# Prompt path: overlap of the last out-projection block with the FFN norm and transposes, and an early start of the first up-projection

A Trainium2 kernel in Tile, reviewed for correctness before it was run.

## The reference

~~~python
import math
import jax, jax.numpy as jnp
from jax import lax
import numpy as np
D_MODEL = 1024
BATCH = 1
SEQ = 512
DEPTH = 1
DEC_BATCH = 1
DEC_SEQ = 1024
PAST_LEN = 128
MIX_WIDTH = D_MODEL
HEAD_DIM = 64
N_HEADS = 8
N_KV = 2
GROUP = N_HEADS // N_KV
ATTN_WIDTH = N_HEADS * HEAD_DIM
CONV_CH = MIX_WIDTH - ATTN_WIDTH
CONV_K = 31
WINDOW = 128
BLOCK = 128
N_BUCKETS = 32
MAX_DISTANCE = 128
D_FF = 2816
FFN_CONV_K = 3
PROJ_WIDTH = ATTN_WIDTH + 2 * N_KV * HEAD_DIM + 2 * CONV_CH
EPS = 1e-6
NEG = -1e30
kernel_name = "hybrid_bidir_window_gqa_conformer_convffn"
def _rmsnorm(x, g):
    x32 = x.astype(jnp.float32)
    y = x32 * lax.rsqrt(jnp.mean(x32 * x32, axis=-1, keepdims=True) + EPS)
    return (y * g.astype(jnp.float32)).astype(x.dtype)
def _layernorm(x, g, b):
    x32 = x.astype(jnp.float32)
    mu = jnp.mean(x32, axis=-1, keepdims=True)
    xc = x32 - mu
    y = xc * lax.rsqrt(jnp.mean(xc * xc, axis=-1, keepdims=True) + EPS)
    return (y * g.astype(jnp.float32) + b.astype(jnp.float32)).astype(x.dtype)
def _dwconv(x, w, b):
    k = w.shape[0]
    pad = (k - 1) // 2
    y = lax.conv_general_dilated(
        x, w[:, None, :].astype(x.dtype), window_strides=(1,), padding=[(pad, pad)],
        dimension_numbers=("NWC", "WIO", "NWC"), feature_group_count=x.shape[-1])
    return y + b.astype(x.dtype)
def _t5_buckets(rel):
    nb = N_BUCKETS // 2
    ret = (rel > 0).astype(jnp.int32) * nb
    n = jnp.abs(rel)
    max_exact = nb // 2
    nf = jnp.maximum(n, 1).astype(jnp.float32)
    large = max_exact + (jnp.log(nf / max_exact) / math.log(MAX_DISTANCE / max_exact)
                         * (nb - max_exact)).astype(jnp.int32)
    large = jnp.minimum(large, nb - 1)
    return ret + jnp.where(n < max_exact, n, large)
def _band_bias(rel_bias):
    qi = jnp.arange(BLOCK, dtype=jnp.int32)[:, None]
    kj = jnp.arange(3 * BLOCK, dtype=jnp.int32)[None, :] - BLOCK
    rel = kj - qi
    vals = rel_bias.astype(jnp.float32)[_t5_buckets(rel)]
    vals = jnp.transpose(vals, (2, 0, 1)).reshape(N_KV, GROUP, BLOCK, 3 * BLOCK)
    band = jnp.abs(rel) <= WINDOW
    return vals, band
def _band_blocks(t, nb):
    b = t.shape[0]
    tp = jnp.pad(t, ((0, 0), (BLOCK, BLOCK), (0, 0), (0, 0))).reshape(b, nb + 2, BLOCK, N_KV, HEAD_DIM)
    return jnp.concatenate([tp[:, :-2], tp[:, 1:-1], tp[:, 2:]], axis=2)
def _window_attn(q, k, v, bias, band, sink):
    b, s, _ = q.shape
    nb = s // BLOCK
    qb = q.reshape(b, nb, BLOCK, N_KV, GROUP, HEAD_DIM)
    kb = _band_blocks(k.reshape(b, s, N_KV, HEAD_DIM), nb)
    vb = _band_blocks(v.reshape(b, s, N_KV, HEAD_DIM), nb)
    kpos = jnp.arange(nb)[:, None] * BLOCK + jnp.arange(3 * BLOCK)[None, :] - BLOCK
    kvalid = (kpos >= 0) & (kpos < s)
    mask = band[None] & kvalid[:, None, :]
    sc = jnp.einsum("bnqhgd,bnkhd->bnhgqk", qb, kb,
                    preferred_element_type=jnp.float32) * (HEAD_DIM ** -0.5)
    sc = sc + bias[None, None]
    sc = jnp.where(mask[None, :, None, None], sc, NEG)
    sk = sink.astype(jnp.float32).reshape(N_KV, GROUP, 1, 1)
    m = jnp.maximum(jnp.max(sc, axis=-1, keepdims=True), sk)
    p = jnp.exp(sc - m)
    denom = jnp.sum(p, axis=-1, keepdims=True) + jnp.exp(sk - m)
    p = (p / denom).astype(v.dtype)
    o = jnp.einsum("bnhgqk,bnkhd->bnqhgd", p, vb)
    return o.reshape(b, s, ATTN_WIDTH)
def _trunk(x, bias, band, norm_attn_g, w_in, attn_sink, conv_dw_w, conv_dw_b, conv_ln_g,
           conv_ln_b, w_out, norm_ffn_g, w_up, ffn_dw_w, ffn_dw_b, w_down, norm_final_g):
    kv_w = N_KV * HEAD_DIM
    for l in range(DEPTH):
        h = _rmsnorm(x, norm_attn_g[l])
        z = h @ w_in[l]
        q = z[..., :ATTN_WIDTH]
        k = z[..., ATTN_WIDTH:ATTN_WIDTH + kv_w]
        v = z[..., ATTN_WIDTH + kv_w:ATTN_WIDTH + 2 * kv_w]
        c0 = ATTN_WIDTH + 2 * kv_w
        ca = z[..., c0:c0 + CONV_CH]
        cb = z[..., c0 + CONV_CH:]
        a_out = _window_attn(q, k, v, bias, band, attn_sink[l])
        c = ca * jax.nn.sigmoid(cb)
        c = _dwconv(c, conv_dw_w[l], conv_dw_b[l])
        c = jax.nn.silu(_layernorm(c, conv_ln_g[l], conv_ln_b[l]))
        x = x + jnp.concatenate([a_out, c], axis=-1) @ w_out[l]
        h = _rmsnorm(x, norm_ffn_g[l])
        u = _dwconv(h @ w_up[l], ffn_dw_w[l], ffn_dw_b[l])
        x = x + (jax.nn.silu(u[..., :D_FF]) * u[..., D_FF:]) @ w_down[l]
    return _rmsnorm(x, norm_final_g)
def setup_inputs(seed: int = 0) -> dict:
    key = jax.random.key(seed)
    ks = jax.random.split(key, 20)
    f32 = jnp.float32
    nrm = lambda k, shape, scale: jax.random.normal(k, shape, f32) * scale
    return {
        "x_prompt": nrm(ks[0], (BATCH, SEQ, D_MODEL), 1.0),
        "x_sample": nrm(ks[1], (DEC_BATCH, DEC_SEQ, D_MODEL), 1.0),
        "rel_bias": nrm(ks[2], (N_BUCKETS, N_HEADS), 0.5),
        "norm_attn_g": 1.0 + nrm(ks[3], (DEPTH, D_MODEL), 0.02),
        "w_in": nrm(ks[4], (DEPTH, D_MODEL, PROJ_WIDTH), D_MODEL ** -0.5),
        "attn_sink": nrm(ks[5], (DEPTH, N_HEADS), 0.5),
        "conv_dw_w": nrm(ks[6], (DEPTH, CONV_K, CONV_CH), CONV_K ** -0.5),
        "conv_dw_b": nrm(ks[7], (DEPTH, CONV_CH), 0.02),
        "conv_ln_g": 1.0 + nrm(ks[8], (DEPTH, CONV_CH), 0.02),
        "conv_ln_b": nrm(ks[9], (DEPTH, CONV_CH), 0.02),
        "w_out": nrm(ks[10], (DEPTH, MIX_WIDTH, D_MODEL), MIX_WIDTH ** -0.5),
        "norm_ffn_g": 1.0 + nrm(ks[11], (DEPTH, D_MODEL), 0.02),
        "w_up": nrm(ks[12], (DEPTH, D_MODEL, 2 * D_FF), D_MODEL ** -0.5),
        "ffn_dw_w": nrm(ks[13], (DEPTH, FFN_CONV_K, 2 * D_FF), FFN_CONV_K ** -0.5),
        "ffn_dw_b": nrm(ks[14], (DEPTH, 2 * D_FF), 0.02),
        "w_down": nrm(ks[15], (DEPTH, D_FF, D_MODEL), D_FF ** -0.5),
        "norm_final_g": 1.0 + nrm(ks[16], (D_MODEL,), 0.02),
    }
def reference(x_prompt, x_sample, rel_bias, norm_attn_g, w_in, attn_sink, conv_dw_w, conv_dw_b,
              conv_ln_g, conv_ln_b, w_out, norm_ffn_g, w_up, ffn_dw_w, ffn_dw_b, w_down,
              norm_final_g):
    bias, band = _band_bias(rel_bias)
    y_prompt = _trunk(x_prompt, bias, band, norm_attn_g, w_in, attn_sink, conv_dw_w, conv_dw_b,
                      conv_ln_g, conv_ln_b, w_out, norm_ffn_g, w_up, ffn_dw_w, ffn_dw_b, w_down,
                      norm_final_g)
    y_sample = _trunk(x_sample, bias, band, norm_attn_g, w_in, attn_sink, conv_dw_w, conv_dw_b,
                      conv_ln_g, conv_ln_b, w_out, norm_ffn_g, w_up, ffn_dw_w, ffn_dw_b, w_down,
                      norm_final_g)
    return (y_prompt, y_sample)
_drawn_inputs = setup_inputs
def setup_inputs(seed=0):
    import zlib
    import numpy as np
    out = dict(_drawn_inputs(seed))
    spreads = {}
    factors = {'norm_attn_g': 5.847,
     'attn_sink': 8.0,
     'conv_dw_b': 13.579,
     'conv_ln_g': 20.672,
     'conv_ln_b': 20.55,
     'norm_ffn_g': 10.892,
     'ffn_dw_b': 11.234,
     'norm_final_g': 23.557}
    for name, (base, spread) in spreads.items():
        noise = np.random.default_rng([zlib.crc32(name.encode()), seed]).standard_normal(out[name].shape)
        drawn = base * np.exp(spread * noise) if base else spread * noise
        out[name] = __import__('jax').numpy.asarray(drawn.astype(out[name].dtype))
    for name, factor in factors.items():
        out[name] = (out[name] * factor).astype(out[name].dtype)
    return out
~~~

## The kernel before

This version passed the check below.

Parts that the change does not touch are left out, as marked.

~~~python
from collections import deque
from contextlib import ExitStack
import concourse.bass as bass
import concourse.tile as tile
from concourse import mybir
from concourse._compat import with_exitstack
from concourse.masks import make_identity
F32 = mybir.dt.float32
F32R = mybir.dt.float32r
BF16 = mybir.dt.bfloat16
AF = mybir.ActivationFunctionType
ALU = mybir.AluOpType
P = 128
D = 1024
KC = D // P
NT = 512
HD = 64
NH = 8
NKV = 2
GRP = NH // NKV
ATT = NH * HD
CCH = 512
CK = 31
PAD = CK // 2
FF = 2816
NJ = FF // P
EPS = 1e-6
NEG = -1e30
QSCALE = HD ** -0.5
COL_K = ATT
COL_V = ATT + NKV * HD
COL_CA = ATT + 2 * NKV * HD
COL_CB = COL_CA + CCH
RA, RB, RBO, RD, RN, RE = 1.2, 0.8, 2.5, 0.55, 0.8, 0.9
CA, CB = 0.9, 0.4
CLO, CD = 0.6, 0.65
NOFF = 4
LOFF = (6, 5, 5)
LEADIN = 8
PH = 544
SCB, SCD = "aapa", "aaap"
WOP, WOA, DW, DW2 = 1, 5, 2, 4
NE = 2
YN = 2
OB = "cbu"
NW = 16
BL = 9
SA, N2, SA2 = 4, 99, 4
KL, WN = 16, 7
LN = 3
ROWS = (1, 1, 1, 1)
LK = 1
AHEAD = (1, 1, 1, 2, 2)
XQ, H2, LATE2 = (1, 5), 2, (4,)
SUM_AT = (4, 6, 8, 10, 12, 14, 16, 18)
XP, HZ = (1, 3, 3, 6), 3
LZ = 6
AP = 1
class Slots:
# ... lines 60 to 64 left out
    def tile(self, shape, dt=F32, nbytes=4, among=None):
# ... lines 66 to 75 left out
        return Held(self, slot, (self.pool(slot[0]) if callable(self.pool) else self.pool).tile([P] + list(shape), dt, tag=slot[0], name=f"{slot[0]}_{self.n}", bufs=1))
# ... lines 77 to 84 left out
def tile_hybrid_encoder(ctx: ExitStack, tc: tile.TileContext, xs, rel_bias, norm_attn_g, w_in,
# ... lines 86 to 88 left out
    cst = ctx.enter_context(tc.tile_pool(name="cst", bufs=1))
    sml = ctx.enter_context(tc.tile_pool(name="sml", bufs=1))
    big = ctx.enter_context(tc.tile_pool(name="big", bufs=1))
    dr = ctx.enter_context(tc.tile_pool(name="dr", bufs=1, space=bass.MemoryType.DRAM))
    ps_guards = [tc.tile_pool(name=f"ps{i}", bufs=1, space=bass.MemoryType.PSUM) for i in range(4)]
# ... lines 94 to 99 left out
    def sm(n):
        return sb.tile([n])
    def bank(job):
        return banks.tile([NT], among=use[job])
    GR = [dict(g=0, nN=1, nb=4, x=xs[0], o=outs[0], T=512), dict(g=1, nN=2, nb=8, x=xs[1], o=outs[1], T=1024)]
    xT = [laid["xpT"], laid["xsT"][0], laid["xsT"][1]]
    nhalf = cst.tile([P, 4], F32, name="nhalf")
    warm = cst.tile([P, 4], F32, name="warm")
    sinkb = cst.tile([P, NH], F32, name="sinkb")
    nsink = cst.tile([P, NH], F32, name="nsink")
    ident = cst.tile([P, P], F32, name="ident")
    vecs = cst.tile([P, 96], F32, name="vecs")
    nc.scalar.dma_start(vecs[:, :72], laid["vecs"])
    nc.gpsimd.memset(nhalf[:], -0.5)
    make_identity(nc, ident)
    def rstd_of(ss, n, out):
        nc.gpsimd.tensor_scalar(out, ss, 1.0 / n, EPS, op0=ALU.mult, op1=ALU.add)
        nc.gpsimd.tensor_tensor(out, out, nhalf[:, :out.shape[1]], op=ALU.pow)
    def load_x(G, tt):
        x = sb.tile([D])
        nc.sync.dma_start(x[:], G["x"][tt * P:(tt + 1) * P, :])
        return x
    def chunk_raw(src, i):
        raw = sb.tile([KC, P])
        nc.sync.dma_start(raw[:].rearrange("p k c -> p (k c)"), src[i])
        return raw
    def split(raw, dve=False):
        shape = list(raw.t.shape[1:])
        hi, lo = sb.tile(shape, F32R), sb.tile(shape, F32R)
# ... lines 129 to 157 left out
    def load_xT(nt):
        n = 1 if nt == 0 else 2
        for k in range(0, KC, n):
            x = sb.tile([n, NT])
# ... lines 162 to 175 left out
    PIECES = ((0, 1), (1, 1), (2, 2), (4, 2), (6, 2))
    def load_first(i, queue):
        k0, n = PIECES[i]
        first_w.append(sb.tile([n, 2 * P]))
# ... lines 180 to 202 left out
    def square_sum(x, ss, k):
        junk = sb.tile([D], BF16, 2)
# ... lines 205 to 209 left out
    def spread(rs, job):
        wide_rs = sb.tile([4, P])
# ... lines 212 to 218 left out
    def transposed(xn, g, h):
        for kc in range(KC):
# ... lines 221 to 223 left out
            hi, lo = sb.tile([NT], F32R), sb.tile([NT], F32R)
# ... lines 225 to 262 left out
    qsd = [dr.tile([4, P, NH, P], F32, name=f"qsd{i}") for i in range(3)]
    vsd = dr.tile([P, 2, NKV, 4, P], F32, name="vsd")
    ksd = dr.tile([HD, NKV, 2, 1024], F32, name="ksd")
    catd = dr.tile([8, P, 2, 4 * P], F32, name="catd")
    cvd = dr.tile([P, 8, 4, 2, P // 2], F32, name="cvd")
    rs2 = cst.tile([P, 12], F32, name="rs2")
    convs, late, kept = deque(), deque(), {}
    def taps(queue, src, w, ntap, noff, first):
        cost = 0.13 + NT / 960.0
        off = list(range(ntap - noff, ntap))
        pacc = sb.tile([NT])
        def offload(k):
# ... lines 275 to 277 left out
            else:
                pr = sb.tile([NT])
# ... lines 280 to 305 left out
    def late_items(c, cp):
# ... lines 307 to 311 left out
        for k, n in ((0, ns), (1, no)):
            d = sb.tile([NT + 64], among="dq")
# ... lines 314 to 325 left out
    def evac(kind, c, nt, src):
        g, n = (0, 0) if nt == 0 else (1, nt - 1)
        rb = rbs[nt]
        T = GR[g]["T"]
        cols = slice(n * NT, (n + 1) * NT)
        if kind == "cb":
            t = sb.tile([NT])
# ... lines 333 to 335 left out
        elif kind == "ca":
            if g == 0:
                cp = sb.tile([T + 64])
# ... lines 339 to 341 left out
            elif n == 0:
                cp = cpads[g, c] = sb.tile([2, PH])
# ... lines 344 to 355 left out
        elif kind == "q":
            hi, lo = sb.tile([NT], F32R), sb.tile([NT], F32R)
            f = sb.tile([NT])
# ... lines 359 to 366 left out
        elif kind == "k":
            hi, lo = sb.tile([NT], F32R), sb.tile([NT], F32R)
# ... lines 369 to 371 left out
            for kv in range(NKV):
                if g == 0:
                    kt[0, kv] = [sb.tile([T], F32R) for _ in range(2)]
# ... lines 375 to 381 left out
        else:
            vs = sb.tile([NT])
# ... lines 384 to 388 left out
            vs = [sb.tile([4, P], F32R) for _ in range(NKV)]
            heads = [slice(kv * HD, (kv + 1) * HD) for kv in range(NKV)]
            whole = sb.tile([4, P])
# ... lines 392 to 405 left out
    def raw_h1(nt, kc):
        t, m = xq.pop((nt, kc))
        x, hi, lo = t[:, m, :], sb.tile([NT], F32R), sb.tile([NT], F32R)
        nc.scalar.activation(hi[:], x, AF.Identity, scale=gA[:, kc:kc + 1])
        nc.vector.scalar_tensor_tensor(lo[:], x, gA[:, kc:kc + 1], hi[:].bitcast(F32), op0=ALU.mult, op1=ALU.subtract)
        h1.setdefault(nt, []).append((hi, lo))
    def first_pieces():
        ws[0], ws[1] = [(Halves([]), Halves([])) for _ in range(2)]
        for (k0, n), w in zip(PIECES, first_w):
            hi, lo = sb.tile([n, 2 * P], F32R), sb.tile([n, 2 * P], F32R)
            for kc in range(k0, k0 + n):
                raw_h1(0, kc)
                if kc == k0:
                    nc.scalar.copy(hi[:], w[:])
                    nc.gpsimd.tensor_tensor(lo[:], w[:], hi[:].bitcast(F32), op=ALU.subtract)
            for c in range(2):
                for full, part in zip(ws[c], (hi, lo)):
                    full.parts += [(Cut(part, c), k) for k in range(n)]
            yield k0, n
    def row_scale(nt):
        ss, rs = sm(4), sm(4)
        for tt in range(4):
            square_sum(xq.pop((nt, "row", tt)), ss[:, tt:tt + 1], tt)
        rstd_of(ss[:], D, rs[:])
        pt = spread(rs, "turn")
        rbs[nt] = sb.tile([NT])
        nc.scalar.copy(rbs[nt][:], pt[:])
    def step(i, nt):
        kind, c, col = order[i]
        pp = bank("step")
        proj(pp[:], ws[i], h1[nt])
        landed(i, nt, pp)
    def landed(i, nt, pp):
        kind, c, col = order[i]
        evac(kind, c, nt, pp[:])
        if kind == "ca" and nt != 1:
            g = min(nt, 1)
            (convs, late)[g].append((conv_items, late_items)[g](c, cpads.pop((g, c))))
        tick()
    def beside(nt, kc, first=False):
        hi, lo = h1[nt][kc]
        for L, R in ((0, hi), (0, lo), (1, hi)):
            for c in range(2):
                nc.tensor.matmul(pps[nt, c][:], ws[c][L][:, kc, :], R[:], start=(kc == 0 and L == 0 and R is hi),
                                 stop=(kc == KC - 1 and L == 1))
    pps = {(0, c): bank("step") for c in range(2)}
    for k0, n in first_pieces():
        for kc in range(k0, k0 + n):
            beside(0, kc)
    first_w.clear()
    cvw = cst.tile([P, 128], F32, name="cvw")
    fw = cst.tile([P, 192], F32, name="fw")
    nc.sync.dma_start(cvw[:, :CK * 4], laid["cvw"])
    drawn(load_xT(2))
    want_raw(2)
    nc.sync.dma_start(fw[:, :132], laid["fw"])
    nc.sync.dma_start(sinkb[:], attn_sink[0].partition_broadcast(P))
    row_scale(0)
    nc.vector.tensor_scalar_mul(cvw[:, :CK * 4], cvw[:, :CK * 4], 0.5)
    csum = cst.tile([P, 64], F32, name="csum")
# ... lines 466 to 468 left out
    drawn(load_rows(1))
    for kc in range(KC):
        raw_h1(1, kc)
    def constants():
# ... lines 473 to 477 left out
    def bias_to_dram():
        oh = sb.tile([NT])
        nc.sync.dma_start(oh[:33, :], onehot)
        rb = cst.tile([33, NH], F32, name="rb")
        nc.sync.dma_start(rb[:32, :], rel_bias)
        nc.vector.memset(rb[32:33, :], NEG)
        pbk = bank("step")
        nc.tensor.matmul(pbk[:NH, :], rb[:33, :], oh[:33, :], start=True, stop=True)
        bv = sb.tile([NT])
        nc.scalar.copy(bv[:NH, :], pbk[:NH, :])
        bvd = dr.tile([NH, NT], F32, name="bvd")
        nc.sync.dma_start(bvd[:], bv[:NH, :])
        d = dr.tile([P, NH, NT], F32, name="bbd")
# ... lines 491 to 493 left out
    def load_bias(n):
        b0 = bbd[:]
        for h in range(0, NH, n):
            bt = sb.tile([n, 3 * P])
            nc.sync.dma_start(bt[:], bass.AP(b0.tensor, b0.offset + h * NT + P - 1, [[NH * NT - 1, P], [NT, n], [1, 3 * P]]))
            bias.extend((bt, e) for e in range(n))
    pace.update(rate=RA, conv=CA, late=0)
    NALL = 4
    for nt in range(3):
        if nt:
            pps.update({(nt, c): bank("step") for c in range(2)})
            for kc in range(KC):
                beside(nt, kc)
        if nt == 1:
            for kc in range(KC):
                raw_h1(2, kc)
            want_w(2)
# ... lines 511 to 533 left out
    rbs.pop(0)
    blocks = [(G, b) for G in GR for b in range(G["nb"])]
    NB = len(blocks)
    qt, cats, units = {}, {}, {}
    def load_q(u):
        if u < 2 * NB and u not in qt:
            q = sb.tile([GRP, P], F32R)
# ... lines 541 to 547 left out
    def scores(u):
# ... lines 549 to 553 left out
        kts = window(i)
        k0, nk = kts[0] * P, len(kts) * P
        off = (kts[0] - b + 1) * P
        q = qt.pop(u)
        negm, den = sm(GRP), sm(GRP)
        pr = []
        for j in range(GRP):
            h = kv * GRP + j
            sc = bank("attn")
            for L in range(2):
                nc.tensor.matmul(sc[:, :nk], q[:, j, :], kt[G["g"], kv][L][:, k0:k0 + nk],
                                 start=(L == 0), stop=(L == 1))
            p = sb.tile([3 * P + 1])
            nc.gpsimd.tensor_copy(p[:, nk:nk + 1], nsink[:, h:h + 1])
            nc.vector.tensor_tensor_reduce(
                out=p[:, :nk], in0=sc[:, :nk], in1=bias[h][0][:, bias[h][1], off:off + nk], scale=-1.0,
                scalar=nsink[:, h:h + 1], op0=ALU.add, op1=ALU.min, accum_out=negm[:, j:j + 1])
            pr.append(p)
            del sc
            if j == 1:
                yield 0.0
        for j in range(GRP):
            nc.scalar.activation(pr[j][:, :nk + 1], pr[j][:, :nk + 1], AF.Exp, scale=-1.0, bias=negm[:, j:j + 1],
                                 accum_out=den[:, j:j + 1])
        nc.vector.reciprocal(den[:], den[:])
        for j in range(GRP):
            eng = (SCB if G["g"] == 0 else SCD)[j]
            if eng == "a":
                nc.scalar.activation(pr[j][:, :nk], pr[j][:, :nk], AF.Identity, scale=den[:, j:j + 1])
            else:
                (nc.vector if eng == "v" else nc.gpsimd).tensor_scalar_mul(pr[j][:, :nk], pr[j][:, :nk], den[:, j:j + 1])
        units[u] = pr
        yield 0.0
    def cat_of(i, part):
        if (i, part) not in cats:
            cats[i, part] = (sb.tile([4, P], F32R), sb.tile([4, P], F32R))
        return cats[i, part]
    def values(u):
# ... lines 592 to 598 left out
        def turn(n):
            pt = bank("attn")
            for j in range(GRP):
                nc.tensor.transpose(pt[:, j * P:(j + 1) * P], pr[j][:, n * P:(n + 1) * P], ident[:])
            hi, lo = sb.tile([NT], F32R), sb.tile([NT], F32R)
            nc.scalar.copy(hi[:], pt[:])
            nc.vector.tensor_tensor(lo[:], pt[:], hi[:].bitcast(F32), op=ALU.subtract)
            ht.append((hi, lo))
        turn(0)
        yield 0.0
        turn(1)
        po = bank("attn")
        for n, k in enumerate(kts):
            yield 0.0
            hi, lo = ht[n]
            v = vt[nt0 + k // 4][kv][:, k % 4, :]
            nc.tensor.matmul(po[:], v, hi[:], start=(n == 0), stop=False)
            nc.tensor.matmul(po[:], v, lo[:], start=False, stop=(n == len(kts) - 1))
            ht[n] = hi = lo = None
            if n + 2 < len(kts):
                turn(n + 2)
        rows = slice(kv * HD, (kv + 1) * HD)
        rest = slice((1 - kv) * HD, (2 - kv) * HD)
        c, d = sb.tile([NT]), sb.tile([NT])
        nc.scalar.copy(c[rows, :], po[rest, :])
        nc.scalar.copy(cat[0][rows, :, :], po[rows, :].rearrange("p (j t) -> p j t", t=P))
        nc.vector.tensor_tensor(d[rows, :], po[rows, :], cat[0][rows, :, :].bitcast(F32).rearrange("p j t -> p (j t)"),
                                op=ALU.subtract)
        nc.gpsimd.tensor_tensor(cat[1][rows, :, :].rearrange("p j t -> p (j t)"), d[rows, :], c[rows, :], op=ALU.add)
        if kv == 1 and G["g"] == 1:
            cats.pop((i, 0))
# ... lines 630 to 632 left out
    def attention(u0, u1, then={}):
        yield from scores(u0)
        for u in range(u0, u1):
            if u + 1 < u1:
                yield from scores(u + 1)
            yield from values(u)
            if u in then:
                yield from then[u]
    def load_cat(i):
        cats[i, 0] = (sb.tile([4, P], F32R), sb.tile([4, P], F32R))
        for L in range(2):
            nc.sync.dma_start(cats[i, 0][L][:].bitcast(F32), catd[blocks[i][1], :, L, :].rearrange("p (j t) -> p j t", t=P))
    def conv_norm(i):
# ... lines 646 to 651 left out
        else:
            held = sb.tile([4, P])
# ... lines 654 to 657 left out
            yield 0.0
        pt = bank("norm")
        for c in range(4):
            nc.tensor.transpose(pt[:, c * P:(c + 1) * P], cv[c], ident[:])
        if G["g"] == 0 and b == G["nb"] - 1:
            kept.clear()
        held = None
        st, mv, rs = sm(6), sm(2), sm(1)
        nc.vector.bn_stats(st[:], pt[:])
        nc.vector.bn_aggr(mv[:], st[:])
        rstd_of(mv[:, 1:2], 1.0, rs[:])
        xh = sb.tile([CCH])
        nc.vector.tensor_scalar(xh[:], pt[:], mv[:, 0:1], rs[:], op0=ALU.subtract, op1=ALU.mult)
        del pt
        for _ in range(YN):
            yield 0.0
        p2 = bank("norm")
        for c in range(4):
            nc.tensor.transpose(p2[:, c * P:(c + 1) * P], xh[:, c * P:(c + 1) * P], ident[:])
        y, t = sb.tile([4, P]), sb.tile([4, P])
        for c in range(4):
            o, n = y[:, c, :], p2[:, c * P:(c + 1) * P]
            if G["g"] == 1:
                o, n = o.rearrange("p (k h) -> p h k", h=2), n.rearrange("p (h k) -> p h k", h=2)
            nc.scalar.activation(o, n, AF.Identity, scale=lng[:, c:c + 1], bias=lnb[:, c:c + 1])
        nc.scalar.activation(t[:], y[:], AF.Tanh)
        nc.vector.scalar_tensor_tensor(t[:], t[:], 1.0, y[:], op0=ALU.add, op1=ALU.mult)
        nc.scalar.copy(cat[0][:], t[:])
        nc.vector.tensor_tensor(cat[1][:], t[:], cat[0][:].bitcast(F32), op=ALU.subtract)
        yield 0.0
    xr, x1, wo = {}, {}, {}
    x1d = [dr.tile([P, D], F32, name=f"x1d{i}") for i in range(12)]
    def out_half(i, n):
        G, b = blocks[i]
        if i not in xr:
            xr[i] = load_x(G, b)
        x = xr[i]
        po = bank("out")
        s = slice(n * NT, (n + 1) * NT)
        for kc in range(KC):
            wh, wl = wo[kc, n]
            ch, cl = (t[:, kc % 4, :] for t in cats[i, kc // 4])
            nc.tensor.matmul(po[:], ch, wh[:], start=(kc == 0), stop=False)
            nc.tensor.matmul(po[:], ch, wl[:], start=False, stop=False)
            nc.tensor.matmul(po[:], cl, wh[:], start=False, stop=(kc == KC - 1))
            if kc % 2 == 1 and kc < KC - 1:
                yield 0.0
        nc.vector.tensor_tensor(x[:, s], po[:], x[:, s], op=ALU.add)
        if n == 1:
            x1[i] = x
            nc.sync.dma_start(x1d[i][:], x[:])
            ss = sm(1)
            junk = sb.tile([D], BF16, 2)
            nc.scalar.activation(junk[:], x[:], AF.Square, accum_out=ss[:])
            rstd_of(ss[:], D, rs2[:, i:i + 1])
            cats.pop((i, 0)), cats.pop((i, 1))
            xr.pop(i)
        yield 0.0
    wor = {}
    def load_wo(kc, n):
        raw = wor[kc, n] = sb.tile([NT])
        nc.sync.dma_start(raw[:], laid["w_out"][n, :, kc, :])
    def load_wo_pair(kc, n):
        both = sb.tile([2, NT])
        nc.sync.dma_start(both[:], laid["w_out"][n, :, kc:kc + 2, :])
        for m in range(2):
            wor[kc + m, n] = Part(both, m)
    def split_wo(kc, n, dve=False):
        raw = wor.pop((kc, n))
        hi, lo = wo[kc, n] = sb.tile([NT], F32R), sb.tile([NT], F32R)
        nc.scalar.copy(hi[:], raw[:])
        (nc.vector if dve else nc.gpsimd).tensor_tensor(lo[:], raw[:], hi[:].bitcast(F32), op=ALU.subtract)
    def load_kv():
        for kv in range(NKV):
            kt[1, kv] = [sb.tile([1024], F32R) for _ in range(2)]
            for L in range(2):
                nc.sync.dma_start(kt[1, kv][L][0:HD, :].bitcast(F32), ksd[:, kv, L, :])
        for n in range(2):
            vt[1 + n] = [sb.tile([4, P], F32R) for _ in range(NKV)]
            for kv in range(NKV):
                nc.sync.dma_start(vt[1 + n][kv][:].bitcast(F32), vsd[:, n, kv])
    def double_keys():
        for kv in range(NKV):
            for L in range(2):
                nc.gpsimd.tensor_copy(kt[1, kv][L][HD:P, :], kt[1, kv][L][0:HD, :].bitcast(F32))
                yield
    h2 = {}
    def make_h2(g, n):
        ts = []
        for i in range(n * 4, n * 4 + 4):
            k = i if g == 0 else 4 + i
            a = sb.tile([D])
            nc.vector.tensor_scalar_mul(a[:], x1.pop(k)[:], rs2[:, k:k + 1])
            ts.append(a)
        h2[g, n] = []
        yield from transposed(ts, gF, h2[g, n])
    use.update(step="b", turn="a", attn="au", norm="au", out="u", gate="b")
    ready = set()
    def normed(i):
        yield from conv_norm(i)
        ready.add(i)
    def prompt_attention():
        yield from attention(0, 8, {u: normed(u - 4) for u in range(4, 8)})
        for kv in range(NKV):
            kt.pop((0, kv))
        vt.pop(0)
    def prompt_out():
        for n in range(2):
            for kc in range(KC):
                if (kc, n) not in wor:
                    load_wo(kc, n)
            yield 0.0
            for kc in range(KC):
                split_wo(kc, n, kc % 2 < DW)
                if kc % 2 == 1:
                    yield 0.0
            for i in range(4):
                if n == 0 and i == 3:
                    for kc in range(WOP):
                        load_wo(kc, 1)
                while i not in ready:
                    yield 0.0
                yield from out_half(i, n)
            wo.clear()
        bias.clear()
        load_bias(1)
        yield from make_h2(0, 0)
    side.append(prompt_attention())
    pace.update(rate=RB, conv=CB, late=0)
    for i in range(npr, nch):
        want_raw(i + 2)
        want_w(i + 1)
        if i == nch - 1:
            for kc in range(0, 4, 2):
                load_wo_pair(kc, 0)
        for nt in range(1, 3):
            step(i, nt)
        ws.pop(i)
    h1.clear()
    rbs.clear()
    use.update(attn="a", norm="b", turn="ubc")
    for i in range(4):
        xr[i] = load_x(*blocks[i])
    load_kv()
    units_of_sample = attention(8, 24)
    out = deque([prompt_out()])
    n, doubling = 0, double_keys()
    while out:
        if side:
            for _ in range(AP):
                if side:
                    advance(side)
            if not side:
                pace.update(late=CLO)
        advance(out)
        n += 1
        if n > 7:
            next(doubling, None)
        if n > 18 and n % (SA if n < N2 else SA2) == 0:
            next(units_of_sample)
    drain(convs)
    seq = [(GR[0], j) for j in range(NJ)]
    upr, upw, dnr, dnw, pus = {}, {}, {}, {}, {}
    def want_up_raw(k, half):
        if k < len(seq):
            upr[k, half] = chunk_raw(laid["w_up"], half * NJ + seq[k][1])
    def want_up(k, half):
        if k < len(seq):
            upw[k, half] = split(upr.pop((k, half)))
    def up_mm(k, half, n):
        if (k, half, n) not in pus:
            pus[k, half, n] = bank("up")
            proj(pus[k, half, n][:], upw[k, half], h2[seq[k][0]["g"], n])
            tick()
    def up_half(k, half):
        G, j = seq[k]
        g, nN = G["g"], G["nN"]
        for n in range(nN):
            up_mm(k, half, n)
        upw.pop((k, half))
        pu = [pus.pop((k, half, n)) for n in range(nN)]
        f = half * NJ + j
        w = lambda t: fw[:, t * 44 + f:t * 44 + f + 1]
        us = []
        def tap(u, c0, c1, src, t):
            nc.vector.scalar_tensor_tensor(u[:, c0:c1], src, w(t), u[:, c0:c1], op0=ALU.mult, op1=ALU.add)
        for n in range(nN):
            u = sb.tile([NT])
            nc.scalar.activation(u[:], pu[n][:], AF.Identity, scale=w(1), bias=fb[:, f:f + 1])
            tap(u, 1, NT, pu[n][:, 0:NT - 1], 0)
            if n > 0:
                tap(u, 0, 1, pu[n - 1][:, NT - 1:NT], 0)
            tap(u, 0, NT - 1, pu[n][:, 1:NT], 2)
            if n < nN - 1:
                tap(u, NT - 1, NT, pu[n + 1][:, 0:1], 2)
            us.append(u)
        return us
    NPAIR, HT = NJ // 2, NT // 2
    gap = {key: dr.tile([P, NPAIR, len(key), HT], F32, name="gap" + "".join(map(str, key)))
           for key in ((1, 8), (2, 4), (7, 5), (6, 3))}
    def gate(k, a, b):
        t, pt = sb.tile([2, HT]), bank("gate")
        nc.scalar.activation(pt[:], a[:], AF.Tanh, scale=0.5)
        nc.vector.scalar_tensor_tensor(pt[:], pt[:], 1.0, a[:], op0=ALU.add, op1=ALU.mult)
        nc.vector.tensor_tensor(t[:].rearrange("p h t -> p (h t)"), pt[:], b[:], op=ALU.mult)
        del pt
        nc.sync.dma_start(gap[((1, 8), (2, 4))[k % 2]][:, k // 2], t[:])
    def sums_of(p):
        e, t, x, y = (sb.tile([2, HT]) for _ in range(4))
# ... lines 867 to 871 left out
        yield
        eng.tensor_tensor(x[:, 0, :], e[:, 0, :], e[:, 1, :], op=ALU.subtract)
        nc.sync.dma_start(gap[7, 5][:, p], x[:])
        yield
        eng.tensor_tensor(y[:, 0, :], x[:, 1, :], e[:, 0, :], op=ALU.subtract)
        yield
        eng.tensor_tensor(y[:, 1, :], t[:, 0, :], y[:, 0, :], op=ALU.subtract)
        nc.sync.dma_start(gap[6, 3][:, p], y[:])
    def ffn_step(k):
        want_up_raw(k + 1, 1)
        ug = up_half(k, 0)
        want_up(k + 1, 0)
        uv = up_half(k, 1)
        want_up_raw(k + 2, 0)
        want_up(k + 1, 1)
        gate(k, ug[0], uv[0])
    use.update(norm="au", turn="a")
    for half in range(2):
        want_up_raw(0, half)
    for half in range(2):
        want_up(0, half)
    want_up_raw(1, 0)
    at = [0]
    fit = set()
    def fitted(i):
        yield from conv_norm(i)
        fit.add(i)
    def tail():
        for kc in range(KC):
            split_wo(kc, 0, kc % 4 < DW2)
            yield 0.0
        use.update(norm="c")
        load_cat(4)
        yield from fitted(4)
        load_cat(5)
        yield from fitted(5)
    def sample():
        beside = tail()
        for _ in units_of_sample:
            yield 0.0
            if at[0] >= KL and not wor and not wo:
                for kc in range(0, KC, 2):
                    load_wo_pair(kc, 0)
            elif wo or wor and not late and not mid:
                next(beside, None)
        kt.clear(), vt.clear(), qt.clear(), bias.clear()
        drain(late)
        yield from beside
        for kc in range(KC):
            load_wo(kc, 1)
        use.update(norm="a")
        pace.update(rate=RN)
        for kc in range(KC):
            split_wo(kc, 1, kc % 4 < DW2)
            yield 0.0
    pace.update(rate=RD, late=0)
    for k in range(NJ):
        at[0] = k
        if k == LK:
            pace.update(late=CD)
        if k == 0:
            side.append(sample())
        ffn_step(k)
    h2.clear()
    use.update(out=OB, turn="u")
    pace.update(rate=RE)
    W2 = 2 * NT
    L, R = slice(0, NT), slice(NT, W2)
    def add(out, a, b, eng=None):
        (eng or nc.vector).tensor_tensor(out, a, b, op=ALU.add)
    def sub(out, a, b, eng=None):
        (eng or nc.vector).tensor_tensor(out, a, b, op=ALU.subtract)
    def split_of(src, dve=False, joint=False):
        if joint and any(f[0][0] == "q" for f in sb.free):
            both = sb.tile([2, NT], F32R, among="q")
            hi, lo = Part(both, 0), Part(both, 1)
        else:
            hi, lo = sb.tile([NT], F32R), sb.tile([NT], F32R)
# ... lines 950 to 952 left out
    gFb = sb.tile([D])
    nc.sync.dma_start(gFb[:], norm_ffn_g[0].partition_broadcast(P))
    A, rows = {}, {}
    def scaled(i):
        t, b = divmod(i - 4, 4)
        x = rows[t, b] = sb.tile([D])
        for s in (R, L) if i >= NB - 2 else (slice(0, D),):
            nc.vector.scalar_tensor_tensor(x[:, s], x1[i][:, s], rs2[:, i:i + 1], gFb[:, s], op0=ALU.mult, op1=ALU.mult)
        x1.pop(i)
    turn_raw, sums = {}, {}
    def turn_block(t, c, ap):
        n, c = divmod(c, 4)
        for b in range(4):
            nc.tensor.transpose(ap[:, b * P:(b + 1) * P], rows[t, b][:, n * NT + c * P:n * NT + (c + 1) * P], ident[:])
    def parts_of(i, c, src, eng, joint=False):
        both = sb.tile([2, NT], F32R, among="q") if joint else None
        hi, lo = A[i, c] = (Part(both, 0), Part(both, 1)) if joint else (sb.tile([NT], F32R), sb.tile([NT], F32R))
        nc.scalar.copy(hi[:], src)
        sub(lo[:], src, hi[:].bitcast(F32), eng)
    def turned(i, get):
        for c in range(4):
            held, ap = get()
            turn_block(0, 4 * (i - 1) + c, ap)
            raw = turn_raw[i, c] = sb.tile([NT])
# ... lines 977 to 980 left out
        if i == 2:
            for b in range(4):
                rows.pop((0, b))
    def turned_second(get):
        for c in range(4):
# ... lines 986 to 991 left out
            if c % 2 == 0:
                both = sb.tile([2, NT], among="q")
            s3, s2 = sums[c] = sb.tile([NT]), Part(both, c % 2)
# ... lines 995 to 1001 left out
        for b in range(4):
            rows.pop((1, b))
    def sum_left(c):
        raw = turn_raw[1, c]
# ... lines 1006 to 1015 left out
    def old_bank():
        b = bank("turn")
        return b, b[:]
    uraw, third_sum, ops, done = {}, {}, {}, set()
    raws = Slots(big, {})
    def reserve(n):
        for slot in [s for s in sb.free if s[0][0] == "q"][:n]:
            sb.free.remove(slot)
            raws.free.append(slot)
    def load_up(j, half):
        if j < NJ:
            r = uraw[j, half] = raws.tile([KC, P])
            nc.sync.dma_start(r[:].rearrange("p k c -> p (k c)"), laid["w_up"][half * NJ + j])
    def block_up(j, half, k):
        return uraw[j, half][:, 4 * k:4 * k + 4, :].rearrange("p k c -> p (k c)")
    def sums_up(j):
        if j < NJ:
            g0, g1, v0, v1 = (block_up(j, half, k) for half in range(2) for k in range(2))
            t = third_sum[j] = sb.tile([NT])
# ... lines 1035 to 1038 left out
    def split_up(j, *which, apart=False):
        if j >= NJ:
            return
        for i in which:
# ... lines 1043 to 1047 left out
            if not apart and any(s[0][0] in "qc" for s in sb.free):
                t = sb.tile([2, NT], F32R)
                hi, lo = Part(t, 0), Part(t, 1)
            else:
                hi, lo = sb.tile([NT], F32R), sb.tile([NT], F32R)
# ... lines 1053 to 1060 left out
    def prod(out, j, i, start, stop, between=None):
        whi, wlo = ops.pop((j, i))
        go = dict(skip_group_check=not start)
        for c in range(4):
            hi, lo = A[i, c]
            s = slice(c * P, (c + 1) * P)
            nc.tensor.matmul(out, whi[:, s], hi[:], start=(start and c == 0), stop=False, **go)
            nc.tensor.matmul(out, whi[:, s], lo[:], start=False, stop=False, **go)
            nc.tensor.matmul(out, wlo[:, s], hi[:], start=False, stop=(stop and c == 3), **go)
            if j == NJ - 1:
                A.pop((i, c))
            if between is not None:
                next(between, None)
    def out_blocks(i, n):
        for _ in out_half(i, n):
            tick()
        if n == 1:
            scaled(i)
    turns_out = [(4, 0), (5, 0), (4, 1), (5, 1)] + [(i, n) for i in range(6, NB - 2) for n in range(2)]
    for i, n in turns_out:
        if n == 0:
            (side.append if i < 8 else side.appendleft)(fitted(i + NE))
        if (i, n) == (8, 0):
            side.append(turned(1, old_bank))
        while not (i in fit and (KC - 1, n) in wo):
            advance(side)
        out_blocks(i, n)
# ... lines 1088 to 1095 left out
    out_blocks(NB - 1, 0)
    for kc in range(KC):
        wo.pop((kc, 0))
    side.append(turned(2, old_bank))
    sums_up(0)
    sums_up(1)
# ... lines 1102 to 1105 left out
    drain(side)
    wo.clear()
    cats.clear()
    gFb = None
    for guard in reversed(ps_guards):
        guard.__exit__(None, None, None)
    ps2 = [ctx.enter_context(tc.tile_pool(name=f"pw{i}", bufs=1, space=bass.MemoryType.PSUM)) for i in range(2)]
    wide_banks = Slots(lambda tag: ps2[int(tag[1])], dict(w=(2, 4096)))
    pt_guard = tc.tile_pool(name="pt", bufs=1, space=bass.MemoryType.PSUM)
    turn_banks = Slots(pt_guard.__enter__(), dict(t=(4, 2048)))
    def wide():
        return wide_banks.tile([W2])
    ga = {(i, p): dr.tile([P, NT], F32, name=f"ga{i}_{p}") for i in range(1, 8) for p in range(NPAIR)}
# ... lines 1119 to 1121 left out
    def armed(out, hi=None):
        hi = hi or A[1, 0][0]
        nc.tensor.matmul(out, hi[:, 0:P], hi[:], start=True, stop=True)
    def first(j):
        if j < NJ:
            pair_banks(j)
            s = st[j]
# ... lines 1129 to 1132 left out
    def sixth(j, between=None):
        s = st[j]
        s["u2"] = sb.tile([NT], among="d" if j < 2 else None)
# ... lines 1136 to 1139 left out
    def seventh(j, between=None, seed=True):
# ... lines 1141 to 1145 left out
        else:
            u3 = sb.tile([NT])
            nc.scalar.copy(u3[:], s["wy"][:, R])
            add(s["x"][:, R], s["x"][:, R], u3[:])
    def fifth(j):
        if j < NJ:
            s = st[j]
            prod(s["wy"][:, L], j, 5, True, True)
            s["p5"] = sb.tile([NT])
            nc.scalar.copy(s["p5"][:], s["wy"][:, L])
    def y_sum(j):
        Y = st[j]["wy"][:, R]
        add(Y, Y, st[j].pop("p5")[:])
    def third(j):
        s = st[j]
        W = s["wy"][:, L]
        prod(W, j, 3, False, True)
        add(W, W, s.pop("u2")[:])
    def dwconv(src, f):
        w = lambda t: fw[:, t * 44 + f:t * 44 + f + 1]
        u = sb.tile([W2])
        nc.scalar.activation(u[:], src[:], AF.Identity, scale=w(1), bias=fb[:, f:f + 1])
        nc.vector.scalar_tensor_tensor(u[:, 1:W2], src[:, 0:W2 - 1], w(0), u[:, 1:W2], op0=ALU.mult, op1=ALU.add)
        nc.vector.scalar_tensor_tensor(u[:, 0:W2 - 1], src[:, 1:W2], w(2), u[:, 0:W2 - 1], op0=ALU.mult, op1=ALU.add)
        return u
    def gate_conv(j):
        s = st[j]
        s["ug"] = dwconv(s.pop("x"), j)
    def gate_tanh(j):
        s = st[j]
        t = s["t"] = sb.tile([W2])
        nc.scalar.activation(t[:], s["ug"][:], AF.Tanh, scale=0.5)
    def gate_part(j):
        gate_conv(j)
        gate_tanh(j)
    even = {}
    def value_part(j):
# ... lines 1183 to 1196 left out
        e, x, y = even.pop(p), sb.tile([W2]), sb.tile([NT], among="qc" if j == NJ - 1 else None)
# ... lines 1198 to 1207 left out
    def turn_bank():
        b = turn_banks.tile([NT])
# ... lines 1210 to 1220 left out
    for j in range(2):
        st[j] = dict(x=wide())
        prod(st[j]["x"][:, L], j, 1, True, True)
        a = sb.tile([NT])
# ... lines 1225 to 1246 left out
    for i in range(2, 4):
        ps2.append(ctx.enter_context(tc.tile_pool(name=f"pw{i}", bufs=1, space=bass.MemoryType.PSUM)))
# ... lines 1249 to 1251 left out
    def arm():
        for j in range(2):
            Y = st[j]["wy"][:, R]
# ... lines 1255 to 1305 left out
    BRIEF = (("a", 1, 0), ("a", 2, 0), ("w", 1, 0))
    def load_next(n):
        for _ in range(n):
            if ahead:
# ... lines 1310 to 1313 left out
                elif key in BRIEF and p % 2 == 0 and p + 1 < NPAIR and roomy:
                    both = sb.tile([2, NT])
                    t, second_half[key, p + 1] = Part(both, 0), Part(both, 1)
                    both = None
                else:
                    t = sb.tile([NT])
# ... lines 1320 to 1333 left out
    ORDER = (1, 2, 5, 6, 7, 4, 3)
# ... lines 1335 to 1343 left out
    def operands(i, p):
# ... lines 1345 to 1367 left out
        if p % 2 == 0:
            n = min(2, NPAIR - p) * HT
            raw = pr.pop((("p", i, 0), p))
            hi, lo = sb.tile([NT], F32R), sb.tile([NT], F32R)
# ... lines 1372 to 1375 left out
    LEAD = 4
    CAP = 24
    HOLD = 2
# ... lines 1379 to 1389 left out
    pair2 = lambda: [sb.tile([W2]) for _ in range(3)]
# ... lines 1391 to 1425 left out
    early = {}
    def squares(ss, n, part, o):
        nc.scalar.activation(o, part, AF.Square, accum_out=ss[:, n:n + 1])
        if n == 0:
            nc.gpsimd.tensor_scalar(ss[:, 0:1], ss[:, 0:1], 1.0, D * EPS, op0=ALU.mult, op1=ALU.add)
    def left_first(tt, z):
        ss, o = early[tt] = sm(2), sb.tile([D + 4])
# ... lines 1433 to 1437 left out
    def finish(blk, parts, tail):
# ... lines 1439 to 1442 left out
        else:
            junk = sb.tile([NT], BF16, 2)
# ... lines 1445 to 1469 left out
    def down_step(k):
# ... lines 1471 to 1504 left out
        if i == 4 and p == XP[0]:
            load_x1(1, 1)
            fins.append(sb.tile([D]))
# ... lines 1508 to 1570 left out
    OTHER = {1: 2, 3: 3, 4: 8, 6: 9, 8: 10, 9: 11}
# ... lines 1572 to 1604 left out
_NAMES = ["x_prompt", "x_sample", "rel_bias", "norm_attn_g", "w_in", "attn_sink", "conv_dw_w",
# ... lines 1606 to 1638 left out
def kernel(**inputs):
# ... lines 1640 to 1645 left out
    for name, a in values.items():
        arrays[f"in_{name}"] = a
        aps[name] = nc.dram_tensor(f"in_{name}", a.shape, F32, kind="ExternalInput").ap()
    oh = _window_onehot(np)
    arrays["in_window_onehot"] = oh
    onehot = nc.dram_tensor("in_window_onehot", oh.shape, F32, kind="ExternalInput").ap()
    laid = {}
    for name, a in _laid_out(np, values).items():
        arrays[f"in_laid_{name}"] = a
        laid[name] = nc.dram_tensor(f"in_laid_{name}", a.shape, F32, kind="ExternalInput").ap()
    yp = nc.dram_tensor("out_prompt", (1, 512, 1024), F32, kind="ExternalOutput").ap()
    ys = nc.dram_tensor("out_sample", (1, 1024, 1024), F32, kind="ExternalOutput").ap()
# ... lines 1658 to 1663 left out
~~~

## The change

The scaling of the prompt's second RMSNorm and its transposition used to start only after all four row blocks had left the out projection. The new code transposes blocks 0 to 2 between the matmuls of `out_half(3, 1)`, and takes block 3's sum of squares in two halves so that its scale is ready sooner. It then computes the first up-projection product on the first 384 columns while block 3 is normalised, and finishes the last 128 columns afterwards. The first `w_up` chunks are loaded and split inside the same generator, so the FFN loop finds its first product done.

~~~diff
--- before.py
+++ after.py
@@ -684,9 +684,9 @@
         nc.vector.scalar_tensor_tensor(t[:], t[:], 1.0, y[:], op0=ALU.add, op1=ALU.mult)
         nc.scalar.copy(cat[0][:], t[:])
         nc.vector.tensor_tensor(cat[1][:], t[:], cat[0][:].bitcast(F32), op=ALU.subtract)
         yield 0.0
-    xr, x1, wo = {}, {}, {}
+    xr, x1, wo, begun = {}, {}, {}, []
     x1d = [dr.tile([P, D], F32, name=f"x1d{i}") for i in range(12)]
     def out_half(i, n):
         G, b = blocks[i]
         if i not in xr:
@@ -702,15 +702,26 @@
             nc.tensor.matmul(po[:], cl, wh[:], start=False, stop=(kc == KC - 1))
             if kc % 2 == 1 and kc < KC - 1:
                 yield 0.0
         nc.vector.tensor_tensor(x[:, s], po[:], x[:, s], op=ALU.add)
+        if i == 3:
+            junk, ss = sb.tile([NT], BF16, 2), sm(1)
+            nc.scalar.activation(junk[:], x[:, s], AF.Square, accum_out=ss[:])
+            if n == 0:
+                begun.append(sm(1))
+                nc.gpsimd.tensor_scalar(begun[0][:], ss[:], 1.0 / D, EPS, op0=ALU.mult, op1=ALU.add)
+            else:
+                rs = rs2[:, i:i + 1]
+                nc.gpsimd.tensor_scalar(rs, ss[:], 1.0 / D, begun.pop()[:], op0=ALU.mult, op1=ALU.add)
+                nc.gpsimd.tensor_tensor(rs, rs, nhalf[:, 0:1], op=ALU.pow)
         if n == 1:
             x1[i] = x
             nc.sync.dma_start(x1d[i][:], x[:])
-            ss = sm(1)
-            junk = sb.tile([D], BF16, 2)
-            nc.scalar.activation(junk[:], x[:], AF.Square, accum_out=ss[:])
-            rstd_of(ss[:], D, rs2[:, i:i + 1])
+            if i != 3:
+                ss = sm(1)
+                junk = sb.tile([D], BF16, 2)
+                nc.scalar.activation(junk[:], x[:], AF.Square, accum_out=ss[:])
+                rstd_of(ss[:], D, rs2[:, i:i + 1])
             cats.pop((i, 0)), cats.pop((i, 1))
             xr.pop(i)
         yield 0.0
     wor = {}
@@ -741,17 +752,57 @@
             for L in range(2):
                 nc.gpsimd.tensor_copy(kt[1, kv][L][HD:P, :], kt[1, kv][L][0:HD, :].bitcast(F32))
                 yield
     h2 = {}
-    def make_h2(g, n):
-        ts = []
-        for i in range(n * 4, n * 4 + 4):
-            k = i if g == 0 else 4 + i
-            a = sb.tile([D])
-            nc.vector.tensor_scalar_mul(a[:], x1.pop(k)[:], rs2[:, k:k + 1])
-            ts.append(a)
-        h2[g, n] = []
-        yield from transposed(ts, gF, h2[g, n])
+    seq = [(GR[0], j) for j in range(NJ)]
+    upr, upw, dnr, dnw, pus = {}, {}, {}, {}, {}
+    def want_up_raw(k, half):
+        if k < len(seq):
+            upr[k, half] = chunk_raw(laid["w_up"], half * NJ + seq[k][1])
+    def want_up(k, half):
+        if k < len(seq):
+            upw[k, half] = split(upr.pop((k, half)))
+    def scaled_row(k):
+        x = x1.pop(k)
+        a = sb.tile([D]) if k == 3 else x
+        nc.vector.tensor_scalar_mul(a[:], x[:], rs2[:, k:k + 1])
+        return a
+    def h2_parts(kc, s, pt):
+        hi, lo = h2[0, 0][kc]
+        nc.scalar.activation(hi[:, s], pt, AF.Identity, scale=gF[:, kc:kc + 1])
+        nc.vector.scalar_tensor_tensor(lo[:, s], pt, gF[:, kc:kc + 1], hi[:, s].bitcast(F32), op0=ALU.mult, op1=ALU.subtract)
+    FEW = slice(0, 3 * P)
+    LAST = slice(3 * P, NT)
+    def first_rows():
+        ts = [scaled_row(i) for i in range(3)]
+        h2[0, 0] = []
+        for kc in range(KC):
+            h2[0, 0].append((sb.tile([NT], F32R), sb.tile([NT], F32R)))
+            pt = bank("turn")
+            for i in range(3):
+                nc.tensor.transpose(pt[:, i * P:(i + 1) * P], ts[i][:, kc * P:(kc + 1) * P], ident[:])
+            h2_parts(kc, FEW, pt[:, FEW])
+            pt = None
+            yield 0.0
+    def last_row():
+        a = scaled_row(3)
+        for k0 in (0, 4):
+            pt = bank("turn")
+            for i in range(4):
+                nc.tensor.transpose(pt[:, i * P:(i + 1) * P], a[:, (k0 + i) * P:(k0 + i + 1) * P], ident[:])
+            for i in range(4):
+                h2_parts(k0 + i, LAST, pt[:, i * P:(i + 1) * P])
+            pt = None
+            yield 0.0
+    def up_part(s):
+        out, (whi, wlo) = pus[0, 0, 0], upw[0, 0]
+        for kc in range(KC):
+            hi, lo = h2[0, 0][kc]
+            nc.tensor.matmul(out[:, s], whi[:, kc, :], hi[:, s], start=(kc == 0), stop=False)
+            nc.tensor.matmul(out[:, s], whi[:, kc, :], lo[:, s], start=False, stop=False)
+            nc.tensor.matmul(out[:, s], wlo[:, kc, :], hi[:, s], start=False, stop=(kc == KC - 1))
+            if kc % 2 == 1:
+                yield 0.0
     use.update(step="b", turn="a", attn="au", norm="au", out="u", gate="b")
     ready = set()
     def normed(i):
         yield from conv_norm(i)
@@ -776,13 +827,30 @@
                     for kc in range(WOP):
                         load_wo(kc, 1)
                 while i not in ready:
                     yield 0.0
+                if (i, n) == (3, 1):
+                    break
                 yield from out_half(i, n)
-            wo.clear()
+            if n == 0:
+                wo.clear()
         bias.clear()
         load_bias(1)
-        yield from make_h2(0, 0)
+        for half in range(2):
+            want_up_raw(0, half)
+        rows = first_rows()
+        for _ in out_half(3, 1):
+            for _ in range(2):
+                next(rows, None)
+            yield 0.0
+        wo.clear()
+        for half in range(2):
+            want_up(0, half)
+        yield from rows
+        pus[0, 0, 0] = bank("up")
+        yield from up_part(FEW)
+        yield from last_row()
+        yield from up_part(LAST)
     side.append(prompt_attention())
     pace.update(rate=RB, conv=CB, late=0)
     for i in range(npr, nch):
         want_raw(i + 2)
@@ -815,16 +883,8 @@
             next(doubling, None)
         if n > 18 and n % (SA if n < N2 else SA2) == 0:
             next(units_of_sample)
     drain(convs)
-    seq = [(GR[0], j) for j in range(NJ)]
-    upr, upw, dnr, dnw, pus = {}, {}, {}, {}, {}
-    def want_up_raw(k, half):
-        if k < len(seq):
-            upr[k, half] = chunk_raw(laid["w_up"], half * NJ + seq[k][1])
-    def want_up(k, half):
-        if k < len(seq):
-            upw[k, half] = split(upr.pop((k, half)))
     def up_mm(k, half, n):
         if (k, half, n) not in pus:
             pus[k, half, n] = bank("up")
             proj(pus[k, half, n][:], upw[k, half], h2[seq[k][0]["g"], n])
@@ -885,12 +945,8 @@
         want_up_raw(k + 2, 0)
         want_up(k + 1, 1)
         gate(k, ug[0], uv[0])
     use.update(norm="au", turn="a")
-    for half in range(2):
-        want_up_raw(0, half)
-    for half in range(2):
-        want_up(0, half)
     want_up_raw(1, 0)
     at = [0]
     fit = set()
     def fitted(i):
~~~

## The check

The check is the build for the chip, then a run in the instruction-level simulator with its race detector on. The run must end, and the outputs must be finite and agree with the reference within bounds. The ways it can end:

A. it passes
B. a data race: two accesses to the same memory (SBUF, PSUM or DRAM) that nothing orders, a PSUM bank conflict among them
C. a semaphore race: a wait that different increments can meet, or an increment or clear that is not ordered with a wait and can change what the wait sees
D. deadlock or hang: instructions wait on each other for ever, whether the build finds the cycle, the simulator stops, or the run times out
E. NaN or inf turns up in an output or on the way
F. wrong values: finite, but they differ from the reference by more than the check allows
G. a read of memory that was never written or still holds another tile's data, or an access out of bounds
H. the build refuses the kernel: no space, an operand or instruction that the hardware rules do not allow, or a check of the builder such as low-precision accumulation
I. the chip stops the program with an error

## The review, before the run

**PSUM bank of the early product.** `pus[0, 0, 0] = bank("up")` receives two groups.
- `up_part(FEW)` opens with `start=(kc == 0)` on columns 0..383 and closes at kc 7 with `wlo`. Only then does `up_part(LAST)` start on columns 384..511.
- By the Trainium skill's PSUM page, the second start clears the written-bits of the whole 2 KiB bank but not its data. The first group adds nothing after that, so its sums stand.
- The kernel already puts four 128-column transposes in one bank and reads them together.
- `up_mm` skips a key already in `pus`, and `up_half(0, 0)` pops the bank and then reads all 512 columns. Four `tick()` calls are lost, three of them in `proj`.

**Transpose banks.** `turn="ubc"` holds during the whole `while out` loop. `first_rows` and `last_row` hold one bank each and drop it with `pt = None` before yielding. Alongside them live `po` in u, or the one `up` bank. In `last_row`, ScalarE and VectorE read slices of one bank; the framework serialises same-bank pairs.

**Trip counts.** `out_half(3, 1)` yields after kc 1, 3 and 5 and once at the end. That is 4 yields with 2 `next(rows, None)` each, so 8 steps, exactly the 8 kc of `first_rows`. `yield from rows` only finishes the frame, and the rows in `ts` stay held until then.

`x1[0..2]` exist at the first step because `out_half(0..2, 1)` came before. The `break` at (3, 1) skips nothing else, and `wo` survives it because of `if n == 0: wo.clear()`.

**Block 3's scale.** n = 0 leaves `ss/D + EPS` in `begun[0]`. n = 1 forms `ss/D + begun`, then the power -0.5, which is the same value as `rstd_of`. The first half of `x` is not written again between the two. `begun.pop()[:]` lets go of its slot before the call, but no tile is taken in between; `x1.pop(k)[:]` in the old code did the same.

**In-place scaling.** Rows 0 to 2 are overwritten while the `x1d` store may still read them. That write-after-read is on a tracked tile, so the write waits. Row 3 takes a fresh tile. Visible uses of prompt rows after this take nothing from `x1`.

**Layout.** `ts[i][:, kc * P:...]` lands at columns `i*P`, and row 3 at 384..511 of the same `hi, lo`. The FEW matmuls read only written columns. `h2[0, 0]` has eight pairs, as `proj` needs for half 1.

**Bias.** There is no yield between `bias.clear()` and `load_bias(1)`. A `scores` generator suspended at j = 1 finds the same heads again.

**Pacing.** The tail of `prompt_out` now yields 4 + 2 + 4 times, probably against 8 before. That moves `units_of_sample` by at most one step. The guard `at[0] >= KL` still needs units left at k = 16.

**Least trusted: SBUF slots.** `h2` (16 tiles of 2 KiB) now lives with `wo` (16), the new bias tiles (8) and two raw chunks.
- 2 KiB class: `wo` 16, `h2` 16, bias 8, block 3's cats 4, `vt` 4, probabilities 8, and about 12 for q, `ht`, c, d and the sample's cat. That is about 68.
- The passing kernel already holds `wo` 16, `h2` 16, bias 8, `vt` 4 and the attention tiles together late in the FFN loop, with `u`, gate and fitted cats beside them. The count there is similar.
- 4 KiB class, around `want_up(0, 1)`: `kt` 4, `ts` 3, `x1[3]` 1, raw 1, split 4, so 13. The FFN loop holds `kt` 4, `upw` 4, raw chunks 2 and `w_out` pairs 4, so about 14.

In-place scaling saves three wide tiles. The slot table is not shown, so this cannot be closed fully. If `h2` spills into wide slots, it keeps them for the whole FFN loop.

**Smaller doubt.** GpSimd `tensor_scalar` mixes an immediate with a `[P, 1]` operand. Each form is used alone elsewhere in the kernel.

Chances: A 73, B 2, C 1, D 4, E 1, F 4, G 3, H 11, I 1.

Forecast: A

## The result

The version passed the check. It also gave the right result on a Trainium2 chip.

## Which parts matter

Each of these was run through the same check:

- the change without its part at lines 706 to 706 (from `if n == 1:`) of the kernel before: read memory that it had not written, or went out of bounds ("RuntimeError: Attempt to read data for sbuf tensor rs2_160 (id: 33) accessed memory that's uninitialized")
- the change without its part at lines 709 to 712 (from `ss = sm(1)`) of the kernel before: passed the check

## Why

**Block 3's scale has one writer.** `rs2[:, 3:4]` used to come from `rstd_of(ss[:], D, rs2[:, i:i + 1])`.
- `if i != 3:` now takes block 3 out of that path, and the added `if i == 3:` block must fill the column. At n = 0 it puts `ss/D + EPS` in `begun[0]`. At n = 1 it adds the second half's `ss/D` and raises the sum to -0.5.
- EPS enters once and the halves cover all 1024 columns, so this is the old formula up to rounding.
- The reader is `scaled_row(3)`, which `last_row` calls after `out_half(3, 1)` has ended.

The runs decide this place. Without the inserted block the guard remained, and the run stopped with "Attempt to read data for sbuf tensor rs2_160 (id: 33) accessed memory that's uninitialized". The message names no column. That it is column 3, read in `scaled_row(3)`, follows from the code.

Without the guard the check passed. Block 3's scale is then written twice, and the later `rstd_of` value is the one read. So the guard only drops repeated work. That run says nothing about the sum of halves; the pass of the full change does.

**Two groups in one bank.** `up_part(FEW)` and `up_part(LAST)` both open with `start=(kc == 0)` in the bank of `pus[0, 0, 0]`. The Trainium skill's PSUM page says that such a start clears the written-bits of the whole bank in the written quadrants and leaves the data.
- The sums in columns 0 to 383 survive because `yield from up_part(FEW)` is exhausted before `yield from up_part(LAST)` begins.
- Had the two generators been interleaved, the next FEW matmul after LAST's start would have overwritten its partial sum. On the chip, wrong values would follow (not run).

**Columns of `h2`.** `first_rows` writes `FEW` of each `hi, lo`, and `up_part(FEW)` reads only that slice. `yield from last_row()` writes the remaining 128 columns before `up_part(LAST)` reads them. Swapping these two lines would read columns not yet written in those tiles (not run).

**Trip counts.** `out_half(3, 1)` yields after kc 1, 3 and 5 and once at its end. Each yield allows two `next(rows, None)`, which makes eight steps for the eight yields of `first_rows`. A different count would leave no `kc` out, because `yield from rows` runs whatever is left.

**Rows scaled in place.** `scaled_row` overwrites rows 0 to 2, whose stores to `x1d` were issued in `out_half`. Both accesses are on a tracked tile, so the overwrite waits for the store. The race detector reported nothing. Row 3 gets its own tile, so its scaling has no such wait.

**Hand-over to the FFN loop.** `up_mm` tests `if (k, half, n) not in pus`, so the first product is not repeated. `upw[0, 0]` stays until `up_half` pops it. `wo` survives the `break` because of `if n == 0: wo.clear()`, and is cleared after `out_half(3, 1)`.

**Not settled.** The build found room for `h2` beside `wo`, the bias tiles and the `w_up` chunks, but nothing printed shows how much is left or which slot sizes `h2` took. No time is given, so whether the overlap gains anything is open.

## On a chip

This version also gave the right result on a Trainium2 chip, so that question is answered for the run made. By the skill's PSUM page the written-bits an earlier kernel left in PSUM persist; both parts of the early product open with a start, so by the code they do not depend on those bits.

## The review in hindsight

The forecast was right. Two steps carried it: the order of `up_part(FEW)` and `up_part(LAST)` in one bank, and the formula for block 3, "the same value as `rstd_of`". The count of eight `first_rows` steps is also correct.

One step was left short. The review compared the value but did not say that `if i != 3:` removes the only other writer of `rs2[:, 3:4]`, which makes the `if i == 3:` block indispensable. The first run with a part left out turned on exactly that. Listing every write to `rs2` would have shown it.

Its least trusted place, the SBUF slots, proved sound for this build, and its own counts had pointed that way. The doubt over a GpSimd `tensor_scalar` with one immediate and one `[P, 1]` operand is closed by the pass and the chip result.

## What to carry to other kernels

When a change takes one index out of a general path and gives it a special one, list every writer and the first reader of that index's result. Here, leaving out the special writer while the exclusion stayed gave an uninitialised read, while leaving out the exclusion merely repeated work. When one PSUM bank receives two accumulation groups in disjoint columns, check that the first has issued its last matmul before the second one's start, since that start clears the written-bits of the whole bank in the quadrants it writes.
